# A change to a kernel

A Trainium2 kernel in Tile. Each change is traced through the code before it is run; then its result is given, and at the end why.

## The inputs

From the reference program:

~~~python
D_MODEL = 1024
BATCH = 1
SEQ = 512
DEPTH = 2
N_A = DEPTH // 2
N_B = DEPTH - N_A
CONV_WIDTH = 31
N_HEADS = 8
HEAD_DIM = 64
V_DIM = 2 * HEAD_DIM
QK_WIDTH = 2 * N_HEADS * HEAD_DIM
V_WIDTH = N_HEADS * V_DIM
N_BUCKETS = 32
MAX_DISTANCE = 128
Q_BLOCK = 128
N_EXPERTS = 16
N_GROUPS = 4
EXPERTS_PER_GROUP = N_EXPERTS // N_GROUPS
TOP_K = 2
D_EXPERT = 512
ALPHA = (2.0 * DEPTH) ** 0.25
BETA = (8.0 * DEPTH) ** -0.25
LN_EPS = 1e-5
kernel_name = "yoco_conformer_diffattn_grouped_moe"
_drawn_inputs = setup_inputs
def setup_inputs(seed: int = 0) -> dict:
    key = jax.random.key(seed)
    ks = jax.random.split(key, 32)
    nrm = jax.random.normal
    D, f32 = D_MODEL, jnp.float32
    w_kv_k = nrm(ks[9], (D, QK_WIDTH), f32) * D ** -0.5
    w_kv_v = nrm(ks[10], (D, V_WIDTH), f32) * D ** -0.5 * BETA
    return {
        "x": nrm(ks[0], (BATCH, SEQ, D), f32),
        "a_w_pw1": nrm(ks[1], (N_A, D, 2 * D), f32) * D ** -0.5,
        "a_b_pw1": 0.02 * nrm(ks[2], (N_A, 2 * D), f32),
        "a_w_dw": nrm(ks[3], (N_A, CONV_WIDTH, D), f32) * CONV_WIDTH ** -0.5,
        "a_b_dw": 0.02 * nrm(ks[4], (N_A, D), f32),
        "a_ln_g": 1.0 + 0.02 * nrm(ks[5], (N_A, D), f32),
        "a_ln_b": 0.02 * nrm(ks[6], (N_A, D), f32),
        "a_w_pw2": nrm(ks[7], (N_A, D, D), f32) * D ** -0.5 * BETA,
        "a_b_pw2": 0.02 * nrm(ks[8], (N_A, D), f32),
        "w_kv": jnp.concatenate([w_kv_k, w_kv_v], axis=1),
        "b_w_q": nrm(ks[11], (N_B, D, QK_WIDTH), f32) * D ** -0.5,
        "b_lambda": 0.1 * nrm(ks[12], (N_B, 4, HEAD_DIM), f32),
        "b_subln_g": 1.0 + 0.02 * nrm(ks[13], (N_B, V_DIM), f32),
        "b_w_o": nrm(ks[14], (N_B, V_WIDTH, D), f32) * V_WIDTH ** -0.5 * BETA,
        "rel_bias": 0.5 * nrm(ks[15], (N_BUCKETS, N_HEADS), f32),
        "ln_mix_g": 1.0 + 0.02 * nrm(ks[16], (DEPTH, D), f32),
        "ln_mix_b": 0.02 * nrm(ks[17], (DEPTH, D), f32),
        "ln_ffn_g": 1.0 + 0.02 * nrm(ks[18], (DEPTH, D), f32),
        "ln_ffn_b": 0.02 * nrm(ks[19], (DEPTH, D), f32),
        "router_w": nrm(ks[20], (D, N_EXPERTS), f32) * D ** -0.5,
        "router_bias": 0.01 * nrm(ks[21], (N_EXPERTS,), f32),
        "moe_w_gate": nrm(ks[22], (DEPTH, N_EXPERTS, D, D_EXPERT), f32) * D ** -0.5,
        "moe_w_up": nrm(ks[23], (DEPTH, N_EXPERTS, D, D_EXPERT), f32) * D ** -0.5,
        "moe_w_down": nrm(ks[24], (DEPTH, N_EXPERTS, D_EXPERT, D), f32) * D_EXPERT ** -0.5 * BETA,
    }
def setup_inputs(seed=0):
    import zlib
    import numpy as np
    out = dict(_drawn_inputs(seed))
    spreads = {}
    factors = {'a_b_pw1': 3.638, 'b_subln_g': 4.482}
    for name, (base, spread) in spreads.items():
        noise = np.random.default_rng([zlib.crc32(name.encode()), seed]).standard_normal(out[name].shape)
        drawn = base * np.exp(spread * noise) if base else spread * noise
        out[name] = __import__('jax').numpy.asarray(drawn.astype(out[name].dtype))
    for name, factor in factors.items():
        out[name] = (out[name] * factor).astype(out[name].dtype)
    return out
~~~

## The kernel

This version passes the check below. Parts that the changes do not touch are left out, as marked.

~~~python
import math
from contextlib import ExitStack
import numpy as np
import concourse.bass as bass
import concourse.tile as tile
from concourse import mybir
from concourse._compat import with_exitstack
F32 = mybir.dt.float32
F32R = mybir.dt.float32r
F16 = mybir.dt.float16
I32 = mybir.dt.int32
AF = mybir.ActivationFunctionType
ALU = mybir.AluOpType
AX = mybir.AxisListType
PSUM = bass.MemoryType.PSUM
DRAM = bass.MemoryType.DRAM
P = 128
D = 1024
T = 512
NT = T // P
KC = D // P
TAPS = 31
HEADS = 8
E = 16
NG = 4
F = 512
EPS = 1e-5
ALPHA = 4.0 ** 0.25
LAM0 = 0.8 - 0.6 * math.exp(-0.3 * 1)
BIG = 1.0e30
MAX_EXTRA = 7
RAW = 4
PE_CHUNKS = (5, 6, 7)
C_ID, C_TRI, C_IOTA, C_TID, C_REV, C_EXP, C_T16 = 0, 128, 256, 384, 388, 404, 420
C_W = 676
L_REL = 384
def shape_constants():
# ... lines 38 to 52 left out
    oh = np.zeros((33, L_REL), np.float32)
# ... lines 54 to 61 left out
def trunk(ctx: ExitStack, tc, x, a_w_pw1, a_b_pw1, a_w_dw, a_b_dw, a_ln_g, a_ln_b, a_w_pw2, a_b_pw2,
# ... lines 63 to 66 left out
    V, A, G, S, PE = nc.vector, nc.scalar, nc.gpsimd, nc.sync, nc.tensor
    uid = [0]
    def nm(s):
        uid[0] += 1
        return f"{s}_{uid[0]}"
    cp = ctx.enter_context(tc.tile_pool(name="cp", bufs=1))
# ... lines 73 to 75 left out
    def psum_plan(**tags):
        pst.close()
        p = pst.enter_context(tc.tile_pool(name=nm("ps"), bufs=1, space=PSUM, reuse_waits="tile"))
# ... lines 79 to 81 left out
    dr = ctx.enter_context(tc.tile_pool(name="dr", bufs=1, space=DRAM))
    def pbank(tag, shape):
        p, n = psum[tag]
        return p.tile(shape, F32, tag=tag, name=nm(tag), bufs=n)
    def bank(shape):
        return pbank("mm", shape)
    def tbank(shape):
        return pbank("tp", shape)
    psum_plan(mm=6, tp=2)
    def piece(src, shape):
        raw = ring.tile(shape, F32, tag="raw", name=nm("raw"), bufs=RAW)
        S.dma_start(raw, src)
        hi = ring.tile(shape, F32R, tag="hi", name=nm("hi"))
        lo = ring.tile(shape, F32R, tag="lo", name=nm("lo"))
        A.activation(hi, raw, AF.Copy)
        V.tensor_tensor(lo, raw, hi.bitcast(F32), op=ALU.subtract)
        return hi, lo
    def split(hi, lo, src):
        A.activation(hi, src, AF.Copy)
        V.tensor_tensor(lo, src, hi.bitcast(F32), op=ALU.subtract)
    def dense_pieces(w, c0):
        v = w[:, c0:c0 + 512].rearrange("(h j p) c -> h p j c", h=2, p=P)
        return [piece(v[h], [P, 4, 512]) for h in range(2)]
    def mm3(acc, sh, sl, mh, ml, first, last):
        PE.matmul(acc, sh, mh, start=first, stop=False)
# ... lines 107 to 113 stand in the diff
    cs = cp.tile([P, C_W - P], F32, name="cs")
    G.dma_start(cs, cst[:, P:C_W])
    tid = cs[:, C_TID - P:C_TID - P + NT]
    rev = cs[:, C_REV - P:C_REV - P + E]
    eidx = cs[:, C_EXP - P:C_EXP - P + E]
    mhalf = cp.tile([P, 8], F32, name="mhalf")
    V.memset(mhalf, -0.5)
    ones = cp.tile([P, P], F32, name="ones")
    V.memset(ones, 1.0)
    ones16 = cp.tile([P, P], F16, name="ones16")
    V.memset(ones16, 1.0)
    tri16 = cp.tile([P, P], F16, name="tri16")
# ... lines 126 to 131 stand in the diff
        t = cp.tile([P, 8], F32, tag="rs_t", name=nm("rs_t"), bufs=4)
        if scale is None:
            V.tensor_scalar(t[:, :n], var, EPS, None, op0=ALU.add)
        else:
            V.tensor_scalar(t[:, :n], var, scale, EPS, op0=ALU.mult, op1=ALU.add)
        G.tensor_tensor(dst, t[:, :n], mhalf[:, :n], op=ALU.pow)
    def layer_norm(r, g_bc, b_bc):
        st = cp.tile([P, 2, 6], F32, tag="ln_st", name=nm("ln_st"), bufs=4)
        for h in range(2):
            V.bn_stats(st[:, h], r[:, h * 512:(h + 1) * 512])
        mv = cp.tile([P, 2], F32, tag="ln_mv", name=nm("ln_mv"), bufs=4)
# ... lines 143 to 150 stand in the diff
        return t
    def transpose_tokens(dsts, src, strided):
        v = src.rearrange("t (p j) -> t j p", j=KC) if strided else src.rearrange("t (j p) -> t j p", p=P)
        for h in range(2):
            pt = tbank([P, 4, P])
            for j in range(4):
                PE.transpose(pt[:, j], v[:, 4 * h + j], ident)
# ... lines 158 to 173 stand in the diff
        sel = t4("sel", [P, NT, E])
        V.tensor_tensor(sel, aff, rb[:, None, :].to_broadcast([P, NT, E]), op=ALU.add)
        s5 = sel.rearrange("p t (g a b) -> p (t g) a b", g=NG, a=2)
        mx = t4("gmx", [P, NT * NG, 2])
        mn = t4("gmn", [P, NT * NG, 2])
        V.tensor_tensor(mx, s5[:, :, :, 0], s5[:, :, :, 1], op=ALU.max)
        V.tensor_tensor(mn, s5[:, :, :, 0], s5[:, :, :, 1], op=ALU.min)
# ... lines 181 to 213 stand in the diff
        PE.matmul(pc[:, 0:NT], tri16, msk, start=True, stop=False)
# ... lines 215 to 240 stand in the diff
        for k in (2, 3):
            V.tensor_scalar(nb2, cnt, float(k * P), None, op0=ALU.is_gt)
            V.tensor_tensor(nb, nb, nb2, op=ALU.add)
        nx = t4("nx", [P, 1])
# ... lines 245 to 270 stand in the diff
                                     in_offset=bass.IndirectOffsetOnAxis(ap=ixcol, axis=0),
                                     bounds_check=T - 1, oob_is_err=False)
                return xg
            def transposed(xg):
                xh = mp.tile([P, KC, P], F32R, tag="xgh", name=nm("xgh"))
                xl = mp.tile([P, KC, P], F32R, tag="xgl", name=nm("xgl"))
                transpose_tokens(lambda h, pt: split(xh[:, 4 * h:4 * h + 4], xl[:, 4 * h:4 * h + 4], pt), xg, True)
                return xh, xl
# ... lines 279 to 281 left out
            def halves_out(w):
                v = w.rearrange("(p j) d -> p j d", j=4)
                return [piece(v[:, 2 * h:2 * h + 2], [P, 2, D]) for h in range(2)]
            def project(xh, xl, w):
                acc = bank([P, F])
                for h in range(2):
                    wh, wl = w[h]
                    for j in range(4):
# ... lines 290 to 296 stand in the diff
                A.activation(sg, g, AF.Silu)
                u = project(xh, xl, halves_in(wu))
                hh = mp.tile([P, F], F32, tag="hh", name=nm("hh"))
                V.tensor_tensor(hh, sg, u, op=ALU.mult)
                hT = mp.tile([P, 4, P], F32R, tag="hTh", name=nm("hTh"))
                hL = mp.tile([P, 4, P], F32R, tag="hTl", name=nm("hTl"))
                hv = hh.rearrange("t (p j) -> t j p", j=4)
                pt = tbank([P, 4, P])
                for j in range(4):
                    PE.transpose(pt[:, j], hv[:, j], ident)
                split(hT, hL, pt)
                wdp = halves_out(wd)
                y = mp.tile([P, D], F32, tag="y", name=nm("y"))
                accs = [bank([P, 512]) for _ in range(2)]
                for h in range(2):
                    wh, wl = wdp[h]
                    for n in range(2):
                        c = slice(n * 512, (n + 1) * 512)
                        for j in range(2):
# ... lines 316 to 410 stand in the diff
        xt = [m0.tile([P, D], F32, name=f"xt{b}") for b in range(NT)]
        for b in range(NT):
            S.dma_start(xt[b], x[0, P * b:P * (b + 1)])
        xh = m0.tile([P, KC, T], F32R, tag="Ah", name="xh")
        xl = m0.tile([P, KC, T], F32R, tag="Al", name="xl")
        y = m0.tile([P, KC, T], F32, name="yconv")
# ... lines 417 to 423 stand in the diff
                transpose_tokens(lambda h, pt: split(xh[:, 4 * h:4 * h + 4, tsl], xl[:, 4 * h:4 * h + 4, tsl], pt),
                                 xt[b], False)
            h = ma.tile([P, KC, T + TAPS - 1], F32, name="hglu")
            G.memset(h[:, :, 0:TAPS - 1], 0.0)
            for half in range(2):
                wa = dense_pieces(w1, 512 * half)
                if half == 0:
                    vr = ring.tile([41, P], F32, tag="raw", name="vr", bufs=RAW)
                    A.dma_start(vr[0:16], a_b_pw1[0].rearrange("(c p) -> c p", p=P))
                    A.dma_start(vr[16:24], a_b_dw[0].rearrange("(c p) -> c p", p=P))
                    A.dma_start(vr[24:32], a_ln_g[0].rearrange("(c p) -> c p", p=P))
                    A.dma_start(vr[32:40], a_ln_b[0].rearrange("(c p) -> c p", p=P))
                    A.dma_start(vr[40:41], b_subln_g)
                    wr = ring.tile([TAPS, D], F32, tag="raw", name="wr", bufs=RAW)
                    A.dma_start(wr, a_w_dw[0])
# ... lines 439 to 441 left out
                    for q in range(2):
                        pt = tbank([P, 4, 32])
# ... lines 444 to 447 left out
                accs = []
                for cc in range(4):
                    acc = bank([P, T])
                    for k in range(KC):
                        wh, wl = wa[k // 4]
# ... lines 453 to 455 left out
                wg = dense_pieces(w1, D + 512 * half)
                for cc in range(4):
                    c = 4 * half + cc
                    acc = bank([P, T])
                    for k in range(KC):
                        wh, wl = wg[k // 4]
                        sl = slice(cc * P, (cc + 1) * P)
                        mm3(acc, wh[:, k % 4, sl], wl[:, k % 4, sl], xh[:, k], xl[:, k], k == 0, k == KC - 1)
                    sg = ma.tile([P, T], F32, tag="sig", name=nm("sig"), bufs=1)
# ... lines 465 to 474 left out
            for c in PE_CHUNKS:
# ... lines 476 to 478 left out
                acc = bank([P, T])
# ... lines 480 to 499 left out
        with tc.tile_pool(name="m0b", bufs=1, reuse_waits="tile") as mb:
            w2p = [dense_pieces(w2, 512 * n) for n in range(2)]
            g0 = vec_bc(mb, ln_mix_g[0], "g0")
            b0 = vec_bc(mb, ln_mix_b[0], "b0")
            st = cp.tile([P, NT, 2, 6], F32, name="cst6")
            for hf in range(2):
                for b in range(NT):
                    pt = tbank([P, 4, P])
                    for j in range(4):
                        PE.transpose(pt[:, j], y[:, 4 * hf + j, P * b:P * (b + 1)], ident)
                    V.bn_stats(st[:, b, hf], pt)
            mv = cp.tile([P, NT, 2], F32, name="cmv")
            for b in range(NT):
                V.bn_aggr(mv[:, b], st[:, b])
            rs = cp.tile([P, NT], F32, name="crs")
# ... lines 515 to 550 stand in the diff
            rh = mb.tile([33, L_REL], F32, name="rh")
            A.dma_start(rh, relhot)
            for h in range(HEADS):
                rbc = mb.tile([33, P], F32, tag="rbc", name=nm("rbc"), bufs=2)
                V.tensor_scalar(rbc, ones[0:33], rel[:, h:h + 1], None, op0=ALU.mult)
                pb = tbank([P, L_REL])
                PE.matmul(pb, rbc, rh, start=True, stop=True)
                bb = mb.tile([P, L_REL], F32, tag="bb", name=nm("bb"), bufs=2)
                V.tensor_copy(bb, pb)
                S.dma_start(brel[h], bb)
            lam4 = mb.tile([P, 4, 64], F32, name="lam4")
            A.dma_start(lam4, b_lambda[0][None, :, :].to_broadcast([P, 4, 64]))
            lj = mb.tile([P, 64], F32, name="lj")
            l2 = cp.tile([P, 2], F32, name="l2")
            for i in range(2):
                V.tensor_tensor_reduce(lj, lam4[:, 2 * i], lam4[:, 2 * i + 1], 1.0, 0.0, op0=ALU.mult, op1=ALU.add,
                                       accum_out=l2[:, i:i + 1])
            A.activation(l2, l2, AF.Exp)
            nlam = cp.tile([P, 1], F32, name="nlam")
            V.tensor_tensor(nlam, l2[:, 1:2], l2[:, 0:1], op=ALU.subtract)
            V.tensor_scalar(nlam, nlam, -LAM0, None, op0=ALU.add)
# ... lines 572 to 594 stand in the diff
                tsl = slice(P * b, P * (b + 1))
                acc = bank([P, 512])
                for k in range(KC):
# ... lines 598 to 610 stand in the diff
                for cc in range(4):
                    acc = bank([P, T])
                    sl = slice(cc * P, (cc + 1) * P)
                    for k in range(KC):
                        wh, wl = wa[k // 4]
# ... lines 616 to 621 stand in the diff
        wo = [dense_pieces(b_w_o[0], 512 * n) for n in range(2)]
        lg = cp.tile([P, NT, E], F32, tag="lg", name=nm("lg"))
        psum_plan(sc=2, po=1, tp=2, mm=1)
        row = {}
        def scores(i, h):
            tsl = slice(P * i, P * (i + 1))
            nk = P * (i + 1)
            nbias = min(nk, 2 * P)
            bp = 64 * (h % 2)
            if h == 0:
                row[i] = dict(ob=at.tile([P, HEADS, P], F32, tag="ob", name=nm("ob"), bufs=2),
                              ss=cp.tile([P, HEADS], F32, tag="ss", name=nm("ss"), bufs=2))
            sc = pbank("sc", [P, 2, T])
# ... lines 635 to 654 left out
        def turn(i, h):
            u = row[i, h]
            pt = tbank([P, 4, P])
# ... lines 658 to 681 left out
        def close_row(i):
            tsl = slice(P * i, P * (i + 1))
            xr = at.tile([P, D], F32, tag="xr1", name=nm("xr1"), bufs=1)
# ... lines 685 to 687 left out
            def osplit(h, pt):
                d = slice(4 * h, 4 * h + 4)
                A.activation(oh_[:, d], pt, AF.Copy, scale=sub[:, 0:1])
                V.scalar_tensor_tensor(ol_[:, d], pt, sub[:, 0:1], oh_[:, d].bitcast(F32),
                                       op0=ALU.mult, op1=ALU.subtract)
            transpose_tokens(osplit, row[i]["ob"].rearrange("t h d -> t (h d)"), False)
            yield
            for n in range(2):
                acc = bank([P, 512])
                for k in range(KC):
                    wh, wl = wo[n][k // 4]
                    mm3(acc, oh_[:, k], ol_[:, k], wh[:, k % 4], wl[:, k % 4], k == 0, k == KC - 1)
                c = slice(512 * n, 512 * (n + 1))
                V.scalar_tensor_tensor(xr[:, c], xr[:, c], ALPHA, acc, op0=ALU.mult, op1=ALU.add)
                yield
            layer_norm(xr, g1, b1)
# ... lines 704 to 709 stand in the diff
            if n < len(units):
                scores(*units[n])
            if 0 <= n - 1 < len(units):
                turn(*units[n - 1])
            if n >= 2:
                values(*units[n - 2])
                if todo and next(todo[0], True):
                    todo.pop(0)
                if units[n - 2][1] == HEADS - 1:
                    todo.append(close_row(units[n - 2][0]))
        for gen in todo:
            for _ in gen:
# ... lines 722 to 734 stand in the diff
        "ln_mix_g", "ln_mix_b", "ln_ffn_g", "ln_ffn_b",
        "router_w", "router_bias", "moe_w_gate", "moe_w_up", "moe_w_down"]
def kernel(**inputs):
    import concourse.bacc as bacc
    from concourse.bass_utils import run_bass_kernel_spmd
    nc = bacc.Bacc("TRN2", target_bir_lowering=False, num_devices=1)
    arrays, args = {}, []
    cst, relhot = shape_constants()
    for name in _INS + ["cst", "relhot"]:
        a = np.ascontiguousarray({"cst": cst, "relhot": relhot}[name] if name in ("cst", "relhot") else inputs[name])
        arrays[f"in_{name}"] = a
        args.append(nc.dram_tensor(f"in_{name}", a.shape, mybir.dt.from_np(a.dtype), kind="ExternalInput").ap())
    args.append(nc.dram_tensor("out", (1, T, D), F32, kind="ExternalOutput").ap())
# ... lines 748 to 751 left out
~~~

## The check

Each version is built for the chip and then run in the instruction-level simulator with its race detector on. The run must end, and the outputs must be finite and agree with the reference within bounds. A version can fail by a data race, a semaphore race, a deadlock, NaN or inf, wrong values, a read of memory that it has not written, or a refusal by the build. The simulator fills memory that was never written with NaN and refuses most reads of bytes that still belong to an earlier tile. Tile gives a tile its slot at its first write; tiles of one tag take their slots in the order in which the code first writes them, while other ready work may be reordered; a deadlock over slots is found when the kernel is built.

## Change 1, to the kernel above

~~~diff
--- before.py
+++ after.py
@@ -107,7 +107,7 @@
         PE.matmul(acc, sh, ml, start=False, stop=False)
         PE.matmul(acc, sl, mh, start=False, stop=last)
     xs = [dr.tile([T, D], F32, name=f"xs{i}") for i in range(3)]
-    ys = [dr.tile([2 * T, D], F32, name=f"ys{i}") for i in range(2)]
+    ys = [dr.tile([T, D], F32, name=f"ys{i}") for i in range(2)]
     brel = dr.tile([HEADS, P, L_REL], F32, name="brel")
     ident = cp.tile([P, P], F32, name="ident")
     A.dma_start(ident, cst[:, C_ID:C_ID + P])
@@ -126,6 +126,8 @@
     V.tensor_copy(tri16, cs[:, C_TRI - P:C_TRI - P + P])
     iota1 = cp.tile([P, P], F16, name="iota1")
     V.tensor_copy(iota1, cs[:, C_IOTA - P:C_IOTA - P + P])
+    tidp = cp.tile([P, NT], F16, name="tidp")
+    V.tensor_scalar(tidp, tid, 1.0, None, op0=ALU.add)
     rw = cp.tile([P, KC, E], F32, name="rw")
     rb = cp.tile([P, E], F32, name="rb")
     def rstd_of(dst, var, n, scale=None):
@@ -143,8 +145,12 @@
         V.bn_aggr(mv, st)
         rs = cp.tile([P, 1], F32, tag="ln_rs", name=nm("ln_rs"), bufs=4)
         rstd_of(rs, mv[:, 1:2], 1)
-        V.scalar_tensor_tensor(r, r, mv[:, 0:1], g_bc, op0=ALU.subtract, op1=ALU.mult)
-        V.scalar_tensor_tensor(r, r, rs[:, 0:1], b_bc, op0=ALU.mult, op1=ALU.add)
+        for h in range(2):
+            c = slice(h * 512, (h + 1) * 512)
+            V.scalar_tensor_tensor(r[:, c], r[:, c], mv[:, 0:1], g_bc[:, c], op0=ALU.subtract, op1=ALU.mult)
+        for h in range(2):
+            c = slice(h * 512, (h + 1) * 512)
+            V.scalar_tensor_tensor(r[:, c], r[:, c], rs[:, 0:1], b_bc[:, c], op0=ALU.mult, op1=ALU.add)
     def vec_bc(pool, src, name):
         t = pool.tile([P, D], F32, name=nm(name), tag=name)
         S.dma_start(t, src[None, :].to_broadcast([P, D]))
@@ -158,16 +164,14 @@
             dsts(h, pt)
     def router_logits(lg, tb, xt, pool, bufs=2):
         rxT = pool.tile([P, KC, P], F32, tag="rxT", name=nm("rxT"), bufs=bufs)
-        transpose_tokens(lambda h, pt: A.activation(rxT[:, 4 * h:4 * h + 4], pt, AF.Copy), xt, True)
+        transpose_tokens(lambda h, pt: A.activation(rxT[:, 4 * h:4 * h + 4], pt, AF.Copy), xt, False)
         pl = tbank([P, E])
         for j in range(KC):
             PE.matmul(pl, rxT[:, j], rw[:, j], start=(j == 0), stop=(j == KC - 1))
         V.tensor_copy(lg[:, tb], pl)
+    def t4(name, shape, dt=F32):
+        return cp.tile(shape, dt, tag=name, name=nm(name))
     def route(lg):
-        def t4(name, shape, dt=F32):
-            return cp.tile(shape, dt, tag=name, name=nm(name))
-        def bc(ap):
-            return ap.to_broadcast([P, NT, E])
         rev_b = rev[:, None, :].to_broadcast([P, NT, E])
         aff = t4("aff", [P, NT, E])
         A.activation(aff, lg, AF.Sigmoid)
@@ -181,33 +185,28 @@
         q1 = t4("gq1", [P, NT * NG])
         q2 = t4("gq2", [P, NT * NG])
         q3 = t4("gq3", [P, NT * NG])
-        V.tensor_tensor(q1, mx[:, :, 0], mx[:, :, 1], op=ALU.max)
         V.tensor_tensor(q2, mx[:, :, 0], mx[:, :, 1], op=ALU.min)
         V.tensor_tensor(q3, mn[:, :, 0], mn[:, :, 1], op=ALU.max)
+        V.tensor_tensor(q1, mx[:, :, 0], mx[:, :, 1], op=ALU.max)
         V.tensor_tensor(q2, q2, q3, op=ALU.max)
         V.tensor_tensor(q1, q1, q2, op=ALU.add)
         q1v = q1.rearrange("p (t g) -> p t g", g=NG)
         m1 = t4("gm1", [P, NT, 1])
-        def first_hot(dst, key, revb, n):
+        def first_hot(dst, key, revb, n, op):
             V.tensor_reduce(m1, key, axis=AX.X, op=ALU.max)
             V.tensor_tensor(dst, key, m1.to_broadcast([P, NT, n]), op=ALU.is_equal)
             V.tensor_tensor(dst, dst, revb, op=ALU.mult)
             V.tensor_reduce(m1, dst, axis=AX.X, op=ALU.max)
-            V.tensor_tensor(dst, dst, m1.to_broadcast([P, NT, n]), op=ALU.is_equal)
-        gh = t4("gh", [P, NT, NG])
-        first_hot(gh, q1v, rev[:, None, 0:NG].to_broadcast([P, NT, NG]), NG)
-        pen = t4("gpen", [P, NT, NG])
-        V.tensor_scalar(pen, gh, -1.0, BIG, op0=ALU.add, op1=ALU.mult)
+            V.tensor_tensor(dst, dst, m1.to_broadcast([P, NT, n]), op=op)
+        gn = t4("gn", [P, NT, NG])
+        first_hot(gn, q1v, rev[:, None, 0:NG].to_broadcast([P, NT, NG]), NG, ALU.not_equal)
         s4 = sel.rearrange("p t (g e) -> p t g e", g=NG)
-        gh_b = gh[:, :, :, None].to_broadcast([P, NT, NG, 4])
-        pen_b = pen[:, :, :, None].to_broadcast([P, NT, NG, 4])
-        V.tensor_tensor(s4, s4, gh_b, op=ALU.mult)
-        V.tensor_tensor(s4, s4, pen_b, op=ALU.add)
+        V.scalar_tensor_tensor(s4, gn[:, :, :, None].to_broadcast([P, NT, NG, 4]), -BIG, s4, op0=ALU.mult, op1=ALU.add)
         o1 = t4("o1", [P, NT, E])
         o2 = t4("o2", [P, NT, E])
-        first_hot(o1, sel, rev_b, E)
+        first_hot(o1, sel, rev_b, E, ALU.is_equal)
         V.scalar_tensor_tensor(sel, o1, -4.0 * BIG, sel, op0=ALU.mult, op1=ALU.add)
-        first_hot(o2, sel, rev_b, E)
+        first_hot(o2, sel, rev_b, E, ALU.is_equal)
         msk = t4("msk", [P, NT, E], F16)
         V.tensor_tensor(msk, o1, o2, op=ALU.add)
         pc = bank([P, NT + 1, E])
@@ -215,26 +214,26 @@
         for b in range(NT - 1):
             PE.matmul(pc[:, b + 1:NT], ones16, msk[:, b:b + 1].to_broadcast([P, NT - 1 - b, E]),
                       start=False, stop=(b == NT - 2))
+        pos = t4("pos", [P, NT, E])
+        V.scalar_tensor_tensor(pos, pc[:, 0:NT], 1.0, msk, op0=ALU.add, op1=ALU.mult)
         for b in range(NT):
             PE.matmul(pc[:, NT], ones16, msk[:, b], start=(b == 0), stop=(b == NT - 1))
-        pos = t4("pos", [P, NT, E])
-        V.scalar_tensor_tensor(pos, pc[:, 0:NT], 1.0, msk, op0=ALU.add, op1=ALU.mult)
+        return dict(pos=pos, msk=msk, aff=aff, pc=pc, m1=m1, gt=o1)
+    def route_gates(R):
+        g, m1 = R["gt"], R["m1"]
+        V.tensor_tensor(g, R["aff"], R["msk"], op=ALU.mult)
+        V.tensor_reduce(m1, g, axis=AX.X, op=ALU.add)
+        V.reciprocal(m1, m1)
+        V.tensor_tensor(g, g, m1.to_broadcast([P, NT, E]), op=ALU.mult)
+        gp = t4("gp", [P, NT, E, 3], F16)
+        V.tensor_copy(gp[:, :, :, 0], g)
+        for k in (1, 2):
+            V.tensor_tensor(g, g, gp[:, :, :, k - 1], op=ALU.subtract)
+            V.tensor_scalar(g, g, 4096.0, None, op0=ALU.mult)
+            V.tensor_copy(gp[:, :, :, k], g)
+        R["gp"] = gp
         cnt = t4("cnt", [P, E])
-        V.tensor_copy(cnt, pc[:, NT])
-        pl = t4("pl", [P, NT, E, 2], F16)
-        tid_b = tid[:, :, None].to_broadcast([P, NT, E])
-        V.tensor_scalar(pl[:, :, :, 0], tid_b, 1.0, None, op0=ALU.add)
-        t2 = t4("t2", [P, NT, E])
-        V.tensor_scalar(t2, tid_b, 2.0, 1.0, op0=ALU.mult, op1=ALU.add)
-        V.tensor_tensor(pl[:, :, :, 1], t2, o2, op=ALU.add)
-        gates = t4("gates", [P, NT, 2])
-        V.tensor_tensor(o1, o1, aff, op=ALU.mult)
-        V.tensor_reduce(gates[:, :, 0:1], o1, axis=AX.X, op=ALU.add)
-        V.tensor_tensor(aff, o2, aff, op=ALU.mult)
-        V.tensor_reduce(gates[:, :, 1:2], aff, axis=AX.X, op=ALU.add)
-        V.tensor_tensor(m1, gates[:, :, 0:1], gates[:, :, 1:2], op=ALU.add)
-        V.reciprocal(m1, m1)
-        V.tensor_tensor(gates, gates, m1.to_broadcast([P, NT, 2]), op=ALU.mult)
+        V.tensor_copy(cnt, R["pc"][:, NT])
         nb = t4("nb", [P, E])
         nb2 = t4("nb2", [P, E])
         V.tensor_scalar(nb, cnt, float(P), None, op0=ALU.is_gt)
@@ -245,26 +244,31 @@
         V.tensor_reduce(nx, nb, axis=AX.X, op=ALU.add)
         nxi = t4("nxi", [P, 1], I32)
         V.tensor_copy(nxi, nx)
-        return dict(pos=pos, pl=pl, o2=o2, gates=gates, nb=nb, nxi=nxi, t2=t2)
+        R["nb"], R["nxi"] = nb, nxi
     def moe(l, R, xsrc, ydst):
         with ExitStack() as st:
             mp = st.enter_context(tc.tile_pool(name=f"moe{l}", bufs=2, reuse_waits="tile"))
-            xg_bufs = []
-            for i in range(3):
-                t = mp.tile([P, D], F32, name=nm("xg"), tag=f"xg{i}", bufs=1)
+            xg_bufs = [mp.tile([P, D], F32, name=f"xg{i}_{l}", tag=f"xg{i}", bufs=1) for i in range(3)]
+            for t in xg_bufs:
                 G.memset(t, 0.0)
-                xg_bufs.append(t)
-            def index_tile(ips, n):
-                pad = mp.tile([P, 4, 2], F32, tag="pad", name=nm("pad"))
-                V.tensor_scalar(pad[:, :n], ips, 0.0, 4096.0, op0=ALU.is_equal, op1=ALU.mult)
-                ix = mp.tile([P, 4, 2], I32, tag="ix", name=nm("ix"), bufs=4)
-                V.scalar_tensor_tensor(ix[:, :n], ips, -1.0, pad[:, :n], op0=ALU.add, op1=ALU.add)
-                return ix
             def onehot(pcol):
                 oh = mp.tile([P, NT, P], F16, tag="oh", name=nm("oh"), bufs=3)
                 V.tensor_tensor(oh, iota1[:, None, :].to_broadcast([P, NT, P]),
                                 pcol.to_broadcast([P, NT, P]), op=ALU.is_equal)
                 return oh
+            def slot_rows(ips, n):
+                pad = mp.tile([P, 4], F32, tag="pad", name=nm("pad"))
+                V.tensor_scalar(pad[:, :n], ips, 0.0, 4096.0, op0=ALU.is_equal, op1=ALU.mult)
+                ix = mp.tile([P, 4], I32, tag="ix", name=nm("ix"), bufs=8)
+                V.scalar_tensor_tensor(ix[:, :n], ips, -1.0, pad[:, :n], op0=ALU.add, op1=ALU.add)
+                return ix
+            def slot_gates(gps, n):
+                sg = mp.tile([P, 4], F32, tag="sgate", name=nm("sgate"), bufs=8)
+                t = mp.tile([P, 4], F32, tag="sgt", name=nm("sgt"))
+                V.tensor_scalar(t[:, :n], gps[:, :, 2], 2.0 ** -24, None, op0=ALU.mult)
+                V.scalar_tensor_tensor(t[:, :n], gps[:, :, 1], 2.0 ** -12, t[:, :n], op0=ALU.mult, op1=ALU.add)
+                V.tensor_tensor(sg[:, :n], t[:, :n], gps[:, :, 0], op=ALU.add)
+                return sg
             def gather(ixcol, i):
                 xg = xg_bufs[i % 3]
                 G.indirect_dma_start(out=xg, out_offset=None, in_=xsrc[:, :],
@@ -290,7 +294,7 @@
                         k = 4 * h + j
                         mm3(acc, xh[:, k], xl[:, k], wh[:, j], wl[:, j], k == 0, k == KC - 1)
                 return acc
-            def expert(wg, wu, wd, xT, ixcol):
+            def expert(wg, wu, wd, xT, ixcol, gcol):
                 xh, xl = xT
                 g = project(xh, xl, halves_in(wg))
                 sg = mp.tile([P, F], F32, tag="sg", name=nm("sg"))
@@ -316,95 +320,118 @@
                             k = 2 * h + j
                             mm3(accs[n], hT[:, k], hL[:, k], wh[:, j, c], wl[:, j, c], k == 0, k == 3)
                 for n in range(2):
-                    A.activation(y[:, n * 512:(n + 1) * 512], accs[n], AF.Copy)
+                    A.activation(y[:, n * 512:(n + 1) * 512], accs[n], AF.Copy, scale=gcol)
                 G.indirect_dma_start(out=ydst[:, :], out_offset=bass.IndirectOffsetOnAxis(ap=ixcol, axis=0),
-                                     in_=y, in_offset=None, bounds_check=2 * T - 1, oob_is_err=False)
+                                     in_=y, in_offset=None, bounds_check=T - 1, oob_is_err=False,
+                                     compute_op=ALU.add)
+            rows, gate = {}, {}
+            def find_rows(es, ohs):
+                ips = tbank([P, len(es)])
+                for k, e in enumerate(es):
+                    ohs[e] = onehot(R["pos"][:, :, e:e + 1])
+                    for b in range(NT):
+                        PE.matmul(ips[:, k:k + 1], ohs[e][:, b], tidp[:, b:b + 1], start=(b == 0), stop=(b == NT - 1))
+                t = slot_rows(ips, len(es))
+                for k, e in enumerate(es):
+                    rows[e] = t[:, k:k + 1]
+            def find_gates(es, ohs):
+                gps = tbank([P, len(es), 3])
+                for k, e in enumerate(es):
+                    for b in range(NT):
+                        PE.matmul(gps[:, k], ohs[e][:, b], R["gp"][:, b, e], start=(b == 0), stop=(b == NT - 1))
+                t = slot_gates(gps, len(es))
+                for k, e in enumerate(es):
+                    gate[e] = t[:, k:k + 1]
+            xT, ohs = {}, {}
+            find_rows([0], ohs)
+            xT[0] = transposed(gather(rows[0], 0))
+            find_rows([1], ohs)
+            nxt = gather(rows[1], 1)
+            route_gates(R)
             n_ovf = nc.values_load(R["nxi"][0:1, 0:1], min_val=0, max_val=MAX_EXTRA)
-            ix = {}
-            def prepare(g4):
-                ips = tbank([P, 4, 2])
-                for k in range(4):
-                    e = 4 * g4 + k
-                    oh = onehot(R["pos"][:, :, e:e + 1])
-                    for b in range(NT):
-                        PE.matmul(ips[:, k], oh[:, b], R["pl"][:, b, e], start=(b == 0), stop=(b == NT - 1))
-                t = index_tile(ips, 4)
-                for k in range(4):
-                    ix[4 * g4 + k] = t[:, k]
-            xg, xT = {}, {}
-            prepare(0)
-            xg[0] = gather(ix[0][:, 0:1], 0)
-            xg[1] = gather(ix[1][:, 0:1], 1)
-            xT[0] = transposed(xg[0])
+            find_gates([0, 1], ohs)
+            def extra_block(j):
+                def t(name, shape, dt=F32):
+                    return mp.tile(shape, dt, tag=name, name=nm(name), bufs=1)
+                nb = R["nb"]
+                pre3 = t("pre3", [P, E, E])
+                V.tensor_tensor(pre3, cs[:, C_T16 - P:C_T16 - P + E * E].rearrange("p (a b) -> p a b", a=E),
+                                nb[:, None, :].to_broadcast([P, E, E]), op=ALU.mult)
+                pre = t("pre", [P, E])
+                V.tensor_reduce(pre, pre3, axis=AX.X, op=ALU.add)
+                pin = t("pin", [P, E])
+                V.tensor_tensor(pin, pre, nb, op=ALU.add)
+                s1 = t("ovs1", [P, E])
+                V.tensor_scalar(s1, pre, float(j), None, op0=ALU.is_le)
+                hot = t("ovhot", [P, E])
+                V.scalar_tensor_tensor(hot, pin, float(j), s1, op0=ALU.is_gt, op1=ALU.mult)
+                ev = t("ovev", [P, 1])
+                V.tensor_tensor(s1, hot, eidx, op=ALU.mult)
+                V.tensor_reduce(ev, s1, axis=AX.X, op=ALU.add)
+                ei = t("ovei", [P, 1], I32)
+                V.tensor_copy(ei, ev)
+                er = nc.values_load(ei[0:1, 0:1], engines=(mybir.EngineType.SP,), min_val=0, max_val=E - 1)
+                V.tensor_scalar(s1, pre, -float(P), float(P * (j + 1)), op0=ALU.mult, op1=ALU.add)
+                V.tensor_tensor(s1, s1, hot, op=ALU.mult)
+                off = t("ovoff", [P, 1])
+                V.tensor_reduce(off, s1, axis=AX.X, op=ALU.add)
+                hot_b = hot[:, None, :].to_broadcast([P, NT, E])
+                w3 = t("ovw3", [P, NT, E])
+                pj = t("ovpj", [P, NT, 1])
+                V.tensor_tensor(w3, R["pos"], hot_b, op=ALU.mult)
+                V.tensor_reduce(pj, w3, axis=AX.X, op=ALU.add)
+                V.tensor_scalar(pj, pj, off[:, 0:1], None, op0=ALU.subtract)
+                gj = t("ovgj", [P, NT, 3], F16)
+                gj32 = t("ovgj32", [P, NT, 3])
+                for k in range(3):
+                    V.tensor_tensor(w3, R["gp"][:, :, :, k], hot_b, op=ALU.mult)
+                    V.tensor_reduce(gj32[:, :, k:k + 1], w3, axis=AX.X, op=ALU.add)
+                V.tensor_copy(gj, gj32)
+                oh = onehot(pj)
+                ips = tbank([P, 1])
+                gps = tbank([P, 1, 3])
+                for b in range(NT):
+                    PE.matmul(ips, oh[:, b], tidp[:, b:b + 1], start=(b == 0), stop=(b == NT - 1))
+                for b in range(NT):
+                    PE.matmul(gps[:, 0], oh[:, b], gj[:, b], start=(b == 0), stop=(b == NT - 1))
+                ix = slot_rows(ips, 1)
+                sg = slot_gates(gps, 1)
+                xg = gather(ix[:, 0:1], E + j)
+                return dict(er=er, ix=ix, sg=sg, xT=transposed(xg))
+            def run_extra(j, blk):
+                with tc.If(n_ovf > j):
+                    if blk is None:
+                        blk = extra_block(j)
+                    def dyn(w):
+                        return w[l, bass.ds(blk["er"], 1)].rearrange("o a b -> (o a) b")
+                    expert(dyn(moe_w_gate), dyn(moe_w_up), dyn(moe_w_down), blk["xT"],
+                           blk["ix"][:, 0:1], blk["sg"][:, 0:1])
+                    if j + 1 < MAX_EXTRA:
+                        run_extra(j + 1, None)
+            groups = {0: [2, 3], 1: [4, 5, 6, 7], 5: [8, 9, 10, 11], 9: [12, 13, 14, 15]}
+            first = None
             for e in range(E):
-                if e % 4 == 0 and e // 4 + 1 < 4:
-                    prepare(e // 4 + 1)
+                if e in groups:
+                    find_rows(groups[e], ohs)
+                    find_gates(groups[e], ohs)
+                cur = nxt
                 if e + 2 < E:
-                    xg[e + 2] = gather(ix[e + 2][:, 0:1], e + 2)
-                expert(moe_w_gate[l, e], moe_w_up[l, e], moe_w_down[l, e], xT[e], ix[e][:, 1:2])
+                    nxt = gather(rows[e + 2], e + 2)
+                expert(moe_w_gate[l, e], moe_w_up[l, e], moe_w_down[l, e], xT[e], rows[e], gate[e])
                 if e + 1 < E:
-                    xT[e + 1] = transposed(xg[e + 1])
-            def extra(j):
-                with tc.If(n_ovf > j):
-                    def t(name, shape, dt=F32):
-                        return mp.tile(shape, dt, tag=name, name=nm(name), bufs=1)
-                    nb = R["nb"]
-                    pre3 = t("pre3", [P, E, E])
-                    V.tensor_tensor(pre3, cs[:, C_T16 - P:C_T16 - P + E * E].rearrange("p (a b) -> p a b", a=E),
-                                    nb[:, None, :].to_broadcast([P, E, E]), op=ALU.mult)
-                    pre = t("pre", [P, E])
-                    V.tensor_reduce(pre, pre3, axis=AX.X, op=ALU.add)
-                    pin = t("pin", [P, E])
-                    V.tensor_tensor(pin, pre, nb, op=ALU.add)
-                    s1 = t("ovs1", [P, E])
-                    V.tensor_scalar(s1, pre, float(j), None, op0=ALU.is_le)
-                    hot = t("ovhot", [P, E])
-                    V.scalar_tensor_tensor(hot, pin, float(j), s1, op0=ALU.is_gt, op1=ALU.mult)
-                    ev = t("ovev", [P, 1])
-                    V.tensor_tensor(s1, hot, eidx, op=ALU.mult)
-                    V.tensor_reduce(ev, s1, axis=AX.X, op=ALU.add)
-                    ei = t("ovei", [P, 1], I32)
-                    V.tensor_copy(ei, ev)
-                    er = nc.values_load(ei[0:1, 0:1], engines=(mybir.EngineType.SP,), min_val=0, max_val=E - 1)
-                    V.tensor_scalar(s1, pre, -float(P), float(P * (j + 1)), op0=ALU.mult, op1=ALU.add)
-                    V.tensor_tensor(s1, s1, hot, op=ALU.mult)
-                    off = t("ovoff", [P, 1])
-                    V.tensor_reduce(off, s1, axis=AX.X, op=ALU.add)
-                    hot_b = hot[:, None, :].to_broadcast([P, NT, E])
-                    w3 = t("ovw3", [P, NT, E])
-                    pj = t("ovpj", [P, NT, 1])
-                    V.tensor_tensor(w3, R["pos"], hot_b, op=ALU.mult)
-                    V.tensor_reduce(pj, w3, axis=AX.X, op=ALU.add)
-                    V.tensor_scalar(pj, pj, off[:, 0:1], None, op0=ALU.subtract)
-                    plj = t("ovplj", [P, NT, 2], F16)
-                    V.tensor_tensor(w3, R["o2"], hot_b, op=ALU.mult)
-                    kk = t("ovkk", [P, NT, 1])
-                    V.tensor_reduce(kk, w3, axis=AX.X, op=ALU.add)
-                    V.tensor_scalar(plj[:, :, 0], tid, 1.0, None, op0=ALU.add)
-                    V.tensor_tensor(plj[:, :, 1:2], kk, R["t2"][:, :, 0:1], op=ALU.add)
-                    oh = onehot(pj)
-                    ips = tbank([P, 1, 2])
-                    for b in range(NT):
-                        PE.matmul(ips[:, 0], oh[:, b], plj[:, b], start=(b == 0), stop=(b == NT - 1))
-                    ixj = index_tile(ips, 1)
-                    xgj = gather(ixj[:, 0, 0:1], E + j)
-                    def dyn(w):
-                        return w[l, bass.ds(er, 1)].rearrange("o a b -> (o a) b")
-                    expert(dyn(moe_w_gate), dyn(moe_w_up), dyn(moe_w_down), transposed(xgj), ixj[:, 0, 1:2])
-                    if j + 1 < MAX_EXTRA:
-                        extra(j + 1)
-            extra(0)
-    def combine(pool, R, xsrc, ysrc, tb, g_bc, b_bc):
-        yt = pool.tile([P, 2, D], F32, tag="yt", name=nm("yt"), bufs=2)
-        S.dma_start(yt, ysrc[2 * P * tb:2 * P * (tb + 1)].rearrange("(p k) d -> p k d", k=2))
-        xr = pool.tile([P, D], F32, tag="xr", name=nm("xr"), bufs=2)
-        S.dma_start(xr, xsrc[P * tb:P * (tb + 1)])
-        r = pool.tile([P, D], F32, tag="cr", name=nm("cr"), bufs=2)
-        A.activation(r, xr, AF.Copy, scale=ALPHA)
-        for k in range(2):
-            V.scalar_tensor_tensor(r, yt[:, k], R["gates"][:, tb, k:k + 1], r, op0=ALU.mult, op1=ALU.add)
+                    xT[e + 1] = transposed(cur)
+                if e == E - 2:
+                    first = extra_block(0)
+            run_extra(0, first)
+    def combine(pool, ysrc, tb, g_bc, b_bc):
+        r = pool.tile([P, D], F32, tag="cr", name=nm("cr"), bufs=4)
+        S.dma_start(r, ysrc[P * tb:P * (tb + 1)])
         layer_norm(r, g_bc, b_bc)
         return r
+    def out_norm(l, st):
+        p = st.enter_context(tc.tile_pool(name=f"on{l}", bufs=1, side="right", reuse_waits="tile"))
+        return vec_bc(p, ln_ffn_g[l], f"gf{l}"), vec_bc(p, ln_ffn_b[l], f"bf{l}")
+    sb0, sb1 = ExitStack(), ExitStack()
     w1 = a_w_pw1[0]
     w2 = a_w_pw2[0]
     with tc.tile_pool(name="m0", bufs=1) as m0:
@@ -417,7 +444,7 @@
         vt = cp.tile([P, 41], F32, name="vt")
         with tc.tile_pool(name="m0a", bufs=1) as ma:
             wT = ma.tile([P, KC, 32], F32, name="wT")
-            A.dma_start(rw, router_w.rearrange("(p j) e -> p j e", j=KC))
+            A.dma_start(rw, router_w.rearrange("(j p) e -> p j e", p=P))
             A.dma_start(rb, router_bias[None, :].to_broadcast([P, E]))
             for b in range(NT):
                 tsl = slice(P * b, P * (b + 1))
@@ -515,36 +542,41 @@
             rstd_of(rs, mv[:, :, 1], NT)
             pm = bank([P, T])
             pr = bank([P, T])
-            for b in range(NT):
-                tsl = slice(P * b, P * (b + 1))
-                dm = mb.tile([P, P], F32, tag="dm", name=nm("dm"), bufs=2)
-                V.tensor_scalar(dm, ident, mv[:, b, 0:1], None, op0=ALU.mult)
-                PE.matmul(pm[:, tsl], ones, dm, start=True, stop=True)
-                d2 = mb.tile([P, P], F32, tag="d2", name=nm("d2"), bufs=2)
-                V.tensor_scalar(d2, ident, rs[:, b:b + 1], None, op0=ALU.mult)
-                PE.matmul(pr[:, tsl], ones, d2, start=True, stop=True)
+            for dst, col in ((pm, mv[:, :, 0:1]), (pr, rs[:, :, None])):
+                dm = mb.tile([P, NT, P], F32, tag="dm", name=nm("dm"), bufs=1)
+                V.tensor_tensor(dm, ident[:, None, :].to_broadcast([P, NT, P]), col.to_broadcast([P, NT, P]), op=ALU.mult)
+                PE.matmul(dst, ones, dm.rearrange("p a b -> p (a b)"), start=True, stop=True)
             sh = m0.tile([P, KC, T], F32R, tag="Ah", name="sh")
             sl_ = m0.tile([P, KC, T], F32R, tag="Al", name="sl")
             lg = cp.tile([P, NT, E], F32, tag="lg", name=nm("lg"))
+            def pw2(acc, b, n, k):
+                wh, wl = w2p[n][k // 4]
+                tsl = slice(P * b, P * (b + 1))
+                mm3(acc, sh[:, k, tsl], sl_[:, k, tsl], wh[:, k % 4], wl[:, k % 4], k == 0, k == KC - 1)
+            early = {(b, n): bank([P, 512]) for b in range(2) for n in range(2)}
+            for c in range(KC):
+                V.tensor_tensor(y[:, c], y[:, c], pm, op=ALU.subtract)
+                V.tensor_tensor(y[:, c], y[:, c], pr, op=ALU.mult)
+                A.activation(y[:, c], y[:, c], AF.Silu, scale=vt[:, 24 + c:25 + c], bias=vt[:, 32 + c:33 + c])
+                split(sh[:, c], sl_[:, c], y[:, c])
+                for b, n in early:
+                    pw2(early[b, n], b, n, c)
             for b in range(NT):
                 tsl = slice(P * b, P * (b + 1))
-                yv = y[:, :, tsl]
-                V.tensor_tensor(yv, yv, pm[:, None, tsl].to_broadcast([P, KC, P]), op=ALU.subtract)
-                V.tensor_tensor(yv, yv, pr[:, None, tsl].to_broadcast([P, KC, P]), op=ALU.mult)
-                for c in range(KC):
-                    A.activation(y[:, c, tsl], y[:, c, tsl], AF.Silu, scale=vt[:, 24 + c:25 + c],
-                                 bias=vt[:, 32 + c:33 + c])
-                split(sh[:, :, tsl], sl_[:, :, tsl], yv)
                 for n in range(2):
-                    acc = bank([P, 512])
-                    for k in range(KC):
-                        wh, wl = w2p[n][k // 4]
-                        mm3(acc, sh[:, k, tsl], sl_[:, k, tsl], wh[:, k % 4], wl[:, k % 4], k == 0, k == KC - 1)
+                    if b < 2:
+                        acc = early[b, n]
+                    else:
+                        acc = bank([P, 512])
+                        for k in range(KC):
+                            pw2(acc, b, n, k)
                     c = slice(512 * n, 512 * (n + 1))
                     V.tensor_tensor(xt[b][:, c], xt[b][:, c], acc, op=ALU.add)
                 layer_norm(xt[b], g0, b0)
                 S.dma_start(xs[0][tsl], xt[b])
-                router_logits(lg, b, xt[b], mb)
+                router_logits(lg, b, xt[b], mb, 1)
+                A.activation(xt[b], xt[b], AF.Copy, scale=ALPHA)
+                S.dma_start(ys[0][tsl], xt[b])
             rel = mb.tile([33, HEADS], F32, name="rel")
             V.memset(rel, 1.0)
             A.dma_start(rel[0:32], rel_bias)
@@ -572,23 +604,29 @@
             sub = cp.tile([P, 1], F32, name="sub")
             V.tensor_scalar(sub, vt[:, 40:41], 1.0 - LAM0, None, op0=ALU.mult)
             R = route(lg)
+    gf, bf = out_norm(0, sb0)
     moe(0, R, xs[0], ys[0])
     with ExitStack() as st:
         xst = ExitStack()
+        vp = st.enter_context(tc.tile_pool(name="m1v", bufs=1, reuse_waits="tile"))
+        vv = vp.tile([P, NT, D], F32, name="vv")
         xp = xst.enter_context(tc.tile_pool(name="m1x", bufs=1, side="right", reuse_waits="tile"))
-        vp = st.enter_context(tc.tile_pool(name="m1v", bufs=1, reuse_waits="tile"))
         xh = xp.tile([P, KC, T], F32R, name="xh1")
         xl = xp.tile([P, KC, T], F32R, name="xl1")
-        vv = vp.tile([P, NT, D], F32, name="vv")
         with tc.tile_pool(name="cmb0", bufs=1, reuse_waits="tile") as cb:
-            gf = vec_bc(cb, ln_ffn_g[0], "gf0")
-            bf = vec_bc(cb, ln_ffn_b[0], "bf0")
             for b in range(NT):
                 tsl = slice(P * b, P * (b + 1))
-                r = combine(cb, R, xs[0], ys[0], b, gf, bf)
+                r = combine(cb, ys[0], b, gf, bf)
                 S.dma_start(xs[1][tsl], r)
                 transpose_tokens(lambda h, pt: split(xh[:, 4 * h:4 * h + 4, tsl], xl[:, 4 * h:4 * h + 4, tsl], pt),
                                  r, False)
+        kq = st.enter_context(tc.tile_pool(name="m1kq", bufs=1, reuse_waits="tile"))
+        kT = kq.tile([P, KC, T], F32, name="kT")
+        qT = kq.tile([P, KC, T], F32, name="qT")
+        bias = kq.tile([P, HEADS, 2 * P], F32, name="bias")
+        br = brel[:, :, :]
+        S.dma_start(bias, bass.AP(tensor=br.tensor, offset=br.offset + P - 1,
+                                  ap=[[L_REL - 1, P], [L_REL * P, HEADS], [1, 2 * P]]))
         for n in range(2):
             wv = dense_pieces(w_kv, D + 512 * n)
             for b in range(NT):
@@ -598,13 +636,6 @@
                     wh, wl = wv[k // 4]
                     mm3(acc, xh[:, k, tsl], xl[:, k, tsl], wh[:, k % 4], wl[:, k % 4], k == 0, k == KC - 1)
                 A.activation(vv[:, b, 512 * n:512 * (n + 1)], acc, AF.Copy)
-        kq = st.enter_context(tc.tile_pool(name="m1kq", bufs=1, reuse_waits="tile"))
-        kT = kq.tile([P, KC, T], F32, name="kT")
-        qT = kq.tile([P, KC, T], F32, name="qT")
-        bias = kq.tile([P, HEADS, 2 * P], F32, name="bias")
-        br = brel[:, :, :]
-        S.dma_start(bias, bass.AP(tensor=br.tensor, offset=br.offset + P - 1,
-                                  ap=[[L_REL - 1, P], [L_REL * P, HEADS], [1, 2 * P]]))
         for dst, w, sc in ((kT, w_kv, 1.0), (qT, b_w_q[0], 0.125)):
             for half in range(2):
                 wa = dense_pieces(w, 512 * half)
@@ -616,6 +647,7 @@
                         mm3(acc, wh[:, k % 4, sl], wl[:, k % 4, sl], xh[:, k], xl[:, k], k == 0, k == KC - 1)
                     A.activation(dst[:, 4 * half + cc], acc, AF.Copy, scale=sc)
         xst.close()
+        sb0.close()
         at = st.enter_context(tc.tile_pool(name="m1a", bufs=1, reuse_waits="tile"))
         g1 = vec_bc(at, ln_mix_g[1], "g1")
         b1 = vec_bc(at, ln_mix_b[1], "b1")
@@ -704,6 +736,8 @@
             S.dma_start(xs[2][tsl], xr)
             yield
             router_logits(lg, i, xr, at, 1)
+            A.activation(xr, xr, AF.Copy, scale=ALPHA)
+            S.dma_start(ys[1][tsl], xr)
         units = [(i, h) for i in reversed(range(NT)) for h in range(HEADS)]
         todo = []
         for n in range(len(units) + 2):
@@ -722,13 +756,13 @@
                 pass
         psum_plan(mm=6, tp=2)
         R = route(lg)
+    gf, bf = out_norm(1, sb1)
     moe(1, R, xs[2], ys[1])
     with tc.tile_pool(name="cmb1", bufs=1, reuse_waits="tile") as cb:
-        gf = vec_bc(cb, ln_ffn_g[1], "gf1")
-        bf = vec_bc(cb, ln_ffn_b[1], "bf1")
         for b in range(NT):
-            r = combine(cb, R, xs[2], ys[1], b, gf, bf)
+            r = combine(cb, ys[1], b, gf, bf)
             S.dma_start(out[0, P * b:P * (b + 1)], r)
+    sb1.close()
     pst.close()
 _INS = ["x", "a_w_pw1", "a_b_pw1", "a_w_dw", "a_b_dw", "a_ln_g", "a_ln_b", "a_w_pw2", "a_b_pw2",
         "w_kv", "b_w_q", "b_lambda", "b_subln_g", "b_w_o", "rel_bias",
~~~

### Trace

**Step 1. Hunks in order.**
- `ys` shrinks to `[T, D]`; `tidp` (F16) is new.
- `layer_norm` works in halves. `router_logits` transposes unstrided. `t4` moves outward.
- `route`: `q1` moves, `first_hot` takes `op`, `gn` replaces `gh`/`pen`, and the `pos` read precedes the count matmuls. Gate work moves to `route_gates` (`gp`, `cnt`, `nb`, `nxi`).
- `moe`: `slot_rows`, `slot_gates`, `find_rows`, `find_gates`; tags `ix` 8, `sgate` 8, `oh` 3, `pad` and `sgt` 2. The scatter becomes an accumulate, and extra block 0 is prepared outside the `If`.
- `combine` reads one row per token. `out_norm` opens pools on the right.
- `router_w` is rearranged. The middle section uses `dm` `[P, NT, P]`, four `early` banks, and scaled `xt` into `ys[0]`.
- Layer 1: `vp` before `xp`, `kq` earlier, `sb0.close()`; `xr` scaled into `ys[1]`; `sb1` around `moe(1)`.

**Step 2. Router layout.** Chunk j of the unstrided transpose holds features `128j + p`. The load `"(j p) e -> p j e"` puts row `128j + p` at `rw[p, j]`. The two changes match. Expert inputs still use `transpose_tokens(..., True)`, which this does not touch.

**Step 3. Layer norm halves.** Both halves finish the subtract and multiply with `mv`, then both apply `rs`. `bn_stats` has already read the original `r`. The arithmetic is unchanged.

**Step 4. Group mask.** `first_hot(gn, ..., ALU.not_equal)` leaves 0 at the chosen group and 1 at the other three. `sel + gn * -1e30` leaves the chosen values and sends the rest to about -1e30. The first pick then drops by 4e30, below the others in its group and below the -1e30 rows, so the second pick stays in the group. The new operand has three free dims, but `s4` is contiguous and `gn` folds t with g, so two dims suffice. The sum stays finite.

**Step 5. The `pc` bank.** `pos` reads columns 0..3 after their group ends. Does `start=True` on `pc[:, NT]` then harm them? The Trainium skill's PSUM page says the first flag clears bits and not data, and nothing accumulates there afterwards. The VectorE read and the later TensorE write share a bank in one tile, so they are serialized. `cnt` reads `pc[:, NT]` in `route_gates`. Only `tp` tiles are written in between, and five other `mm` slots stay free.

**Step 6. Gate planes.** With g at most 1, the residual after F16 is at most about 2^-12, so times 4096 it is at most about 1; the next plane behaves alike. `slot_gates` uses weights 1, 2^-12 and 2^-24. The one-hot matmul selects a single token, so each sum is exact. g is `aff*msk` over its sum, the same normalization as `gates`. It overwrites `o1`, whose last use was the `msk` sum. `tidp` holds 1..512, exact in F16.

**Step 7. Row indices.** Empty slot: `ips` = 0, pad 4096, ix = 4095, above `T - 1` = 511, so gather and scatter skip it. Real slot: token id. Rows in `ydst` are token ids too, matching `[T, D]`. Does one scatter repeat an index? A token has at most one slot per expert, so no; the DMA page's duplicate warning is met. Across experts the same row is accumulated twice. All scatters name `ydst[:, :]`, so Tile's write-after-write tracking orders them by completion, which the DMA page requires. The first content comes from `S.dma_start(ys[0][tsl], xt[b])`, also tracked. Accumulate DMA must come from GpSimd, and it does.

**Step 8. `oh` slots: a cycle?** `oh` has three slots and `ohs[e]` is now held until `find_gates`. Start: oh0 and oh1 take two slots; both are read by `find_gates([0, 1])`, which waits only on `route_gates`. At e=0, oh2 takes slot three, and oh3 takes oh0's after the gate matmul. At e=1 the list is 4, 5, 6, 7: oh4..oh6 fill the slots, and oh7 needs oh4 released, whose last reader is the gate matmul for k=0, written after the row matmuls of oh7. That gate matmul needs `gp`, oh4 and a `tp` bank. `tp` has two: `ips` took one at its first write (k=0), `gps` is next in code order, and the earlier transpose banks drain through `split`. No operand comes from oh7. It is ready work that may be placed ahead of the stalled row matmul, and the two groups sit in separate banks. So oh4 is freed, oh7 is written, and `ips` completes. The cycle opens only because ready work may be reordered; held to written order, it would be a deadlock. The same holds at e=5 and e=9.

**Step 9. Look-ahead.** e=0 gathers rows[2], found in that same trip. e=2 gathers rows[4], found at e=1. e=6 gathers 8 (found at 5), and e=10 gathers 12 (found at 9). e=13 gathers 15 into `xg0`; at e=14 `cur` is that tile. Extra block 0 uses 16 % 3 = 1, last read when xT[13] was made. Its `xgh` slot is xT[14]'s, free after expert 14; xT[15] is in the other. `ix` sees seven tiles by then, under eight.

**Step 10. Extra block without overflow.** `nb` = 0 gives `hot` = 0, `ev` = 0, `off` = 0, `pj` = 0. `iota1` begins at 1 (an all-zero `pos` must match nothing), so `oh` is zero, ix = 4095, and the gather writes nothing. `xg1` holds finite data. `er` = 0 is in range. With overflow, `pj` minus `off` yields 1..128 for the block, and `gj` is an exact copy of one expert's planes.

**Step 11. Convolution output.** `pm`, `pr` and four `early` tiles fill exactly `mm=6`. Each `early` group owns a bank, so interleaving k across groups clears no other group's bits. At b=2 the new `acc` takes the slot of `pm`, whose last read is at c=7. No circular wait. `dm` flattened is 512 fp32 columns, one bank; ones times diagonal gives the same broadcast. The second `dm` waits for the first matmul.

**Step 12. Scaling in place.** `A.activation(xt[b], xt[b], AF.Copy, scale=ALPHA)` follows the store to `xs[0]` and the transposes; both are tracked reads. `combine` then needs only ALPHA·x plus the gated sum, which `ys` holds. Layer 1 does the same, in `close_row`'s tail after the last yield; `next(todo[0], True)` runs it for the earlier rows and the `for _ in gen` loop drains the last one, all before `route`.

**Step 13. Pools.** Right side: `on0` opens, `m1x` opens, `xst.close()`, `sb0.close()`: last in, first out. Left: `m1v`, `cmb0` opened and closed, then `kq`. The bias load reads `brel`, written earlier. `on0` adds 8 KiB during `moe` and the projections; `cmb0` drops from about 40 to 16 KiB, and `rxT` loses 4 KiB in `m0b`. The ring's depth is left out, so no total can be formed. The projection phase, at 88 + 8 KiB before ring and `cp`, remains an open space risk.

**Step 14. Weighing.** No certain fault emerged. The riskiest new access is the fourth `onehot` write into oh4's slot, closed by `PE.matmul(gps[:, k], ohs[e][:, b], R["gp"][:, b, e], ...)` being ready without oh7. After it come the accumulating scatters, closed by tracking on `ydst`, and the unseen space total. The forecast is a pass, with a build-time slot deadlock as the main alternative.

Verdict before the run: it passes the check (chance of passing: 75 in 100).

### Result

The version deadlocked.

~~~text
DeadlockException: Deadlock detected!
Tile xgh_828_4742 (needed by I-4674, BassTileConditionalBlock from kernel.py::402) is waiting for a slot of tag 'xgh' of pool 'moe0' (bufs=2); only 1 of that tag's slots is held (by xgh_749_4395), but this control-flow block can't start until as many are free as its body uses.
If the tiles on a line above must be live at the same time, raise bufs= for their tag or give some of them another tag.
  line 782, in kernel: with tile.TileContext(nc) as tc:
~~~

## Trying a fix

The message names a control-flow block of `moe0` that cannot start: its body needs `xgh_828`, `bufs=2`, and one slot is held by `xgh_749`. Counting `nm` calls, `xgh_749` is the tile made by `first = extra_block(0)`; 28 names of expert 15, 28 of the outer body's first expert and 23 more lead to `xgh_828`, made by `extra_block(1)` in the nested `If`. Blocks 1 to 6 take `xgh` tiles in turn, so the nested body evidently wants both slots before it starts. Yet `xgh_749` is read only inside the outer `If`, ahead of the nested one, by `blk["xT"]`. Preparing block 0 outside the `If` set this off; `xgl` has the same cycle. One repair is to keep block 0's transposes off the rotating slots. Raising `bufs` to 3 might only raise the body's demand, so separate single-slot tags are surer.

~~~diff
--- before.py
+++ after.py
@@ -276,7 +276,7 @@
                                      bounds_check=T - 1, oob_is_err=False)
                 return xg
-            def transposed(xg):
-                xh = mp.tile([P, KC, P], F32R, tag="xgh", name=nm("xgh"))
-                xl = mp.tile([P, KC, P], F32R, tag="xgl", name=nm("xgl"))
+            def transposed(xg, tag="xg", n=2):
+                xh = mp.tile([P, KC, P], F32R, tag=tag + "h", name=nm(tag + "h"), bufs=n)
+                xl = mp.tile([P, KC, P], F32R, tag=tag + "l", name=nm(tag + "l"), bufs=n)
                 transpose_tokens(lambda h, pt: split(xh[:, 4 * h:4 * h + 4], xl[:, 4 * h:4 * h + 4], pt), xg, True)
                 return xh, xl
@@ -398,5 +398,6 @@
                 sg = slot_gates(gps, 1)
                 xg = gather(ix[:, 0:1], E + j)
-                return dict(er=er, ix=ix, sg=sg, xT=transposed(xg))
+                xt_ = transposed(xg, "xfirst", 1) if j == 0 else transposed(xg)
+                return dict(er=er, ix=ix, sg=sg, xT=xt_)
             def run_extra(j, blk):
                 with tc.If(n_ovf > j):
~~~

Both `xgh` and `xgl` slots are free once expert 15 ends, so the body can start. Block 0 also holds one `ix` and one `sgate` tile, leaving seven of eight for the body's six. The new tags add 8 KiB per partition; the printed tiles of `moe0` with `on0` then come to about 75 KiB, under the 88 KiB of the projection phase that already fitted. Later faults, such as space with `on0` during projections or a slot wait in layer 1, may have been hidden. Chance of passing: 77 in 100.

The patched version passed the check.

The run confirms that with block 0's `xgh` and `xgl` tiles under their own tags the build gets through and the outputs agree; no chip ran it. The patch cures the fault for the check, keeps block 0 prepared ahead and gives up 8 KiB per partition. The cause's "28 names" per expert guesses at `halves_in`, whose lines are left out. The runs do not separate the `xgh` and `xgl` hunks.

## Why change 1 failed

The rule is that a control-flow block starts as a unit: of a tag whose earlier tiles its body does not use, as many slots as its body uses must be free first, and a tile that is written before an `If` and read inside it keeps its slot until that `If` ends, so an `If` nested in it still finds the slot held.

Before the change `xgj` was gathered and transposed inside `extra`, under `tc.If(n_ovf > j)`. No `xgh` or `xgl` tile crossed the boundary, so the blocks took turns on two slots. `ix` and `sgate` now cross it too, but one held plus six in the body is seven, under `bufs=8`.

On a chip. The build stops while the instructions are being ordered, so no program exists and nothing reaches a chip.

The trace in hindsight. Step 9 stopped short. It said of extra block 0: "Its `xgh` slot is xT[14]'s, free after expert 14; xT[15] is in the other." That rotation is right, but it settles only how the tile obtains a slot. It was assumed, without a check, that the tile is also released in time.

The printed `blk["xT"]` under `tc.If(n_ovf > j)` shows the last read inside the block, and `run_extra(j + 1, None)` below it leads to more `transposed` calls in the same body.

Step 1 noted "extra block 0 is prepared outside the `If`", yet steps 9 and 10 followed only its entry slots and its values. Step 9 likewise counted seven `ix` tiles up to block 0 and left out the six inside the body; that count happens to fit eight slots.

Step 14 kept a slot deadlock as the main alternative but tied it to `oh`. The patched version has the same `oh` order and builds, which agrees with step 8's conclusion.

To carry over. When a tile is made outside a Tile `If` and read inside it, but not in an `If` nested there, count for each such tag the slots held across the boundary plus the slots the nested body uses, against `bufs`.
